# Spreading the load and hi/lo split of the first SSM output-projection operand over the background GEMM steps

A Trainium2 kernel in Tile, reviewed for correctness before it was run.

## The reference

~~~python
import jax, jax.numpy as jnp
from jax import lax
import numpy as np
D_MODEL = 1024
BATCH = 1
SEQ = 1024
DEPTH = 1
N_META = 16
CONF_DIM = D_MODEL
CONF_KERNEL = 31
SSM_EXPAND = 2
D_INNER = SSM_EXPAND * D_MODEL
SSM_HEADDIM = 64
SSM_HEADS = D_INNER // SSM_HEADDIM
SSM_GROUPS = 4
HEADS_PER_GROUP = SSM_HEADS // SSM_GROUPS
D_STATE = 128
SSM_CONV = 7
CHUNK = 128
META_PAD = CHUNK - N_META
XBC_DIM = D_INNER + 2 * SSM_GROUPS * D_STATE
D_FF = -(-8 * D_MODEL // (3 * 256)) * 256
IN_SPLITS = (CONF_DIM, CONF_DIM, D_INNER, D_INNER, SSM_GROUPS * D_STATE, SSM_GROUPS * D_STATE,
             SSM_HEADS, SSM_HEADS, D_MODEL, D_MODEL)
IN_DIM = sum(IN_SPLITS)
EPS = 1e-6
kernel_name = "gated_conformer_bissd_hybrid_block"
def rmsnorm(x, g):
    xf = x.astype(jnp.float32)
    y = xf * lax.rsqrt(jnp.mean(xf * xf, axis=-1, keepdims=True) + EPS)
    return (y * g.astype(jnp.float32)).astype(x.dtype)
def layernorm(x, g, b):
    xf = x.astype(jnp.float32)
    mu = jnp.mean(xf, axis=-1, keepdims=True)
    var = jnp.mean(jnp.square(xf - mu), axis=-1, keepdims=True)
    y = (xf - mu) * lax.rsqrt(var + EPS)
    return (y * g.astype(jnp.float32) + b.astype(jnp.float32)).astype(x.dtype)
def gated_rmsnorm(y, z, w):
    shp = y.shape
    v = y.astype(jnp.float32) * jax.nn.silu(z.astype(jnp.float32))
    v = v.reshape(shp[:-1] + (SSM_GROUPS, shp[-1] // SSM_GROUPS))
    v = v * lax.rsqrt(jnp.mean(v * v, axis=-1, keepdims=True) + EPS)
    return (v.reshape(shp) * w.astype(jnp.float32)).astype(y.dtype)
def dwconv(x, w, b):
    k, c = w.shape
    half = (k - 1) // 2
    y = lax.conv_general_dilated(x, w[:, None, :].astype(x.dtype), window_strides=(1,),
                                 padding=[(half, half)], dimension_numbers=('NWC', 'WIO', 'NWC'),
                                 feature_group_count=c)
    return y + b
def segsum(v):
    t = v.shape[-1]
    vv = jnp.broadcast_to(v[..., :, None], v.shape + (t,))
    vv = jnp.where(jnp.tril(jnp.ones((t, t), dtype=bool), -1), vv, 0.0)
    s = jnp.cumsum(vv, axis=-2)
    return jnp.where(jnp.tril(jnp.ones((t, t), dtype=bool), 0), s, -jnp.inf)
def ssd_chunked(xh, dt, a, bm, cm):
    b, t, g, e, p = xh.shape
    n = bm.shape[-1]
    nc = t // CHUNK
    xdt = (xh * dt[..., None]).reshape(b, nc, CHUNK, g, e, p)
    adt = jnp.moveaxis((dt * a).reshape(b, nc, CHUNK, g, e), 2, -1)
    bc = bm.reshape(b, nc, CHUNK, g, n)
    cc = cm.reshape(b, nc, CHUNK, g, n)
    a_cum = jnp.cumsum(adt, axis=-1)
    lmat = jnp.exp(segsum(adt))
    cb = jnp.einsum('bclgn,bcsgn->bcgls', cc, bc)
    y_diag = jnp.einsum('bcgels,bcsgep->bclgep', cb[:, :, :, None] * lmat, xdt)
    decay_states = jnp.exp(a_cum[..., -1:] - a_cum)
    states = jnp.einsum('bclgn,bcgel,bclgep->bcgepn', bc, decay_states, xdt)
    tot = jnp.pad(a_cum[..., -1], ((0, 0), (1, 0), (0, 0), (0, 0)))
    decay_chunk = jnp.exp(segsum(jnp.moveaxis(tot, 1, -1)))
    states = jnp.concatenate([jnp.zeros_like(states[:, :1]), states], axis=1)
    states_in = jnp.einsum('bgezc,bcgepn->bzgepn', decay_chunk, states)[:, :-1]
    y_off = jnp.einsum('bclgn,bcgepn,bcgel->bclgep', cc, states_in, jnp.exp(a_cum))
    return (y_diag + y_off).reshape(b, t, g, e, p)
def pad_front(v):
    return jnp.pad(v, ((0, 0), (META_PAD, 0)) + ((0, 0),) * (v.ndim - 2))
def mixer_block(h, w_in, conv_dw_w, conv_dw_b, conv_ln_g, conv_ln_b, conv_out_w,
                ssm_conv_w, ssm_conv_b, dt_bias_f, dt_bias_b, a_log_f, a_log_b,
                ssm_d, ssm_norm_w, ssm_out_w, w_o):
    bsz, length, _ = h.shape
    offs = [int(o) for o in np.cumsum(IN_SPLITS)[:-1]]
    u = h @ w_in
    g_val, g_gate, z, xs, bs, cs, dtf, dtb, gate_conv, gate_ssm = jnp.split(u, offs, axis=-1)
    a = g_val * jax.nn.sigmoid(g_gate)
    a = dwconv(a, conv_dw_w, conv_dw_b)
    a = jax.nn.silu(layernorm(a, conv_ln_g, conv_ln_b))
    y_conv = a @ conv_out_w
    xbc = jax.nn.silu(dwconv(jnp.concatenate([xs, bs, cs], axis=-1), ssm_conv_w, ssm_conv_b))
    xs, bs, cs = jnp.split(xbc, [D_INNER, D_INNER + SSM_GROUPS * D_STATE], axis=-1)
    xh = xs.astype(jnp.float32).reshape(bsz, length, SSM_GROUPS, HEADS_PER_GROUP, SSM_HEADDIM)
    bm = bs.astype(jnp.float32).reshape(bsz, length, SSM_GROUPS, D_STATE)
    cm = cs.astype(jnp.float32).reshape(bsz, length, SSM_GROUPS, D_STATE)
    shp_dt = (bsz, length, SSM_GROUPS, HEADS_PER_GROUP)
    dt_f = jax.nn.softplus((dtf + dt_bias_f).astype(jnp.float32)).reshape(shp_dt)
    dt_b = jax.nn.softplus((dtb + dt_bias_b).astype(jnp.float32)).reshape(shp_dt)
    a_f = -jnp.exp(a_log_f.astype(jnp.float32)).reshape(SSM_GROUPS, HEADS_PER_GROUP)
    a_b = -jnp.exp(a_log_b.astype(jnp.float32)).reshape(SSM_GROUPS, HEADS_PER_GROUP)
    xp, bp, cp = pad_front(xh), pad_front(bm), pad_front(cm)
    dfp, dbp = pad_front(dt_f), pad_front(dt_b)
    rev = lambda v: jnp.flip(v, axis=1)
    y_fwd = ssd_chunked(xp, dfp, a_f, bp, cp)
    y_bwd = rev(ssd_chunked(rev(xp), rev(dbp), a_b, rev(bp), rev(cp)))
    d_skip = ssm_d.astype(jnp.float32).reshape(SSM_GROUPS, HEADS_PER_GROUP)[..., None]
    y = (y_fwd + y_bwd)[:, META_PAD:] + d_skip * xh
    y = y.reshape(bsz, length, D_INNER).astype(h.dtype)
    y_ssm = gated_rmsnorm(y, z, ssm_norm_w) @ ssm_out_w
    merged = jax.nn.sigmoid(gate_conv) * y_conv + jax.nn.sigmoid(gate_ssm) * y_ssm
    return merged @ w_o
def swiglu(h, w_gate, w_up, w_down):
    return (jax.nn.silu(h @ w_gate) * (h @ w_up)) @ w_down
def setup_inputs(seed: int = 0) -> dict:
    key = jax.random.key(seed)
    ks = jax.random.split(key, 24)
    f32 = jnp.float32
    nrm = lambda k, shp, s: jax.random.normal(k, shp, f32) * s
    dt0 = jnp.exp(jax.random.uniform(ks[12], (DEPTH, SSM_HEADS), f32) * (np.log(0.1) - np.log(0.001)) + np.log(0.001))
    dt1 = jnp.exp(jax.random.uniform(ks[13], (DEPTH, SSM_HEADS), f32) * (np.log(0.1) - np.log(0.001)) + np.log(0.001))
    inv_softplus = lambda d: d + jnp.log(-jnp.expm1(-d))
    return {
        "x": nrm(ks[0], (BATCH, SEQ, D_MODEL), 1.0),
        "meta_tokens": nrm(ks[1], (N_META, D_MODEL), 1.0),
        "norm_mix": 1.0 + nrm(ks[2], (DEPTH, D_MODEL), 0.02),
        "w_in": nrm(ks[3], (DEPTH, D_MODEL, IN_DIM), D_MODEL ** -0.5),
        "conv_dw_w": nrm(ks[4], (DEPTH, CONF_KERNEL, CONF_DIM), CONF_KERNEL ** -0.5),
        "conv_dw_b": nrm(ks[5], (DEPTH, CONF_DIM), 0.02),
        "conv_ln_g": 1.0 + nrm(ks[6], (DEPTH, CONF_DIM), 0.02),
        "conv_ln_b": nrm(ks[7], (DEPTH, CONF_DIM), 0.02),
        "conv_out_w": nrm(ks[8], (DEPTH, CONF_DIM, D_MODEL), CONF_DIM ** -0.5),
        "ssm_conv_w": nrm(ks[9], (DEPTH, SSM_CONV, XBC_DIM), SSM_CONV ** -0.5),
        "ssm_conv_b": nrm(ks[10], (DEPTH, XBC_DIM), 0.02),
        "dt_bias_f": inv_softplus(dt0),
        "dt_bias_b": inv_softplus(dt1),
        "a_log_f": jnp.log(jax.random.uniform(ks[14], (DEPTH, SSM_HEADS), f32, 1.0, 16.0)),
        "a_log_b": jnp.log(jax.random.uniform(ks[15], (DEPTH, SSM_HEADS), f32, 1.0, 16.0)),
        "ssm_d": 1.0 + nrm(ks[16], (DEPTH, SSM_HEADS), 0.02),
        "ssm_norm_w": 1.0 + nrm(ks[17], (DEPTH, D_INNER), 0.02),
        "ssm_out_w": nrm(ks[18], (DEPTH, D_INNER, D_MODEL), D_INNER ** -0.5),
        "w_o": nrm(ks[19], (DEPTH, D_MODEL, D_MODEL), D_MODEL ** -0.5),
        "norm_ffn": 1.0 + nrm(ks[20], (DEPTH, D_MODEL), 0.02),
        "w_gate": nrm(ks[21], (DEPTH, D_MODEL, D_FF), D_MODEL ** -0.5),
        "w_up": nrm(ks[22], (DEPTH, D_MODEL, D_FF), D_MODEL ** -0.5),
        "w_down": nrm(ks[23], (DEPTH, D_FF, D_MODEL), D_FF ** -0.5),
        "norm_final": 1.0 + nrm(ks[11], (D_MODEL,), 0.02),
    }
def reference(x, meta_tokens, norm_mix, w_in, conv_dw_w, conv_dw_b, conv_ln_g, conv_ln_b,
              conv_out_w, ssm_conv_w, ssm_conv_b, dt_bias_f, dt_bias_b, a_log_f, a_log_b,
              ssm_d, ssm_norm_w, ssm_out_w, w_o, norm_ffn, w_gate, w_up, w_down, norm_final):
    bsz = x.shape[0]
    meta = jnp.broadcast_to(meta_tokens[None].astype(x.dtype), (bsz, N_META, x.shape[-1]))
    hs = jnp.concatenate([meta, x], axis=1)
    for i in range(DEPTH):
        hn = rmsnorm(hs, norm_mix[i])
        hs = hs + mixer_block(hn, w_in[i], conv_dw_w[i], conv_dw_b[i], conv_ln_g[i], conv_ln_b[i],
                              conv_out_w[i], ssm_conv_w[i], ssm_conv_b[i], dt_bias_f[i], dt_bias_b[i],
                              a_log_f[i], a_log_b[i], ssm_d[i], ssm_norm_w[i], ssm_out_w[i], w_o[i])
        hs = hs + swiglu(rmsnorm(hs, norm_ffn[i]), w_gate[i], w_up[i], w_down[i])
    return rmsnorm(hs, norm_final)[:, N_META:]
_first_inputs = setup_inputs
def setup_inputs(seed=0):
    import zlib
    import numpy as np
    out = dict(_first_inputs(seed))
    spreads = {}
    factors = {'norm_mix': 3.213,
     'conv_dw_b': 4.818,
     'conv_ln_g': 7.409,
     'conv_ln_b': 8.0,
     'ssm_conv_b': 3.61,
     'ssm_d': 8.0,
     'ssm_norm_w': 5.601,
     'norm_ffn': 4.552,
     'norm_final': 2.826}
    for name, (base, spread) in spreads.items():
        noise = np.random.default_rng([zlib.crc32(name.encode()), seed]).standard_normal(out[name].shape)
        drawn = base * np.exp(spread * noise) if base else spread * noise
        out[name] = __import__('jax').numpy.asarray(drawn.astype(out[name].dtype))
    for name, factor in factors.items():
        out[name] = (out[name] * factor).astype(out[name].dtype)
    return out
_narrow_inputs = setup_inputs
def setup_inputs(seed=0):
    out = dict(_narrow_inputs(seed))
    wider = {'conv_ln_g': 3.25, 'conv_ln_b': 3.23, 'ssm_d': 12.0, 'ssm_norm_w': 3.2, 'norm_final': 3.18}
    for name, times in wider.items():
        mean = out[name].mean()
        out[name] = (mean + times * (out[name] - mean)).astype(out[name].dtype)
    return out
_drawn_inputs = setup_inputs
def setup_inputs(seed=0):
    import zlib
    import numpy as np
    out = dict(_drawn_inputs(seed))
    spreads = {}
    factors = {'ssm_d': 4.618}
    for name, (base, spread) in spreads.items():
        noise = np.random.default_rng([zlib.crc32(name.encode()), seed]).standard_normal(out[name].shape)
        drawn = base * np.exp(spread * noise) if base else spread * noise
        out[name] = __import__('jax').numpy.asarray(drawn.astype(out[name].dtype))
    for name, factor in factors.items():
        out[name] = (out[name] * factor).astype(out[name].dtype)
    return out
~~~

## The kernel before

This version passed the check below.

Parts that the change does not touch are left out, as marked.

~~~python
from contextlib import ExitStack
from itertools import cycle
import concourse.bass as bass
import concourse.tile as tile
from concourse import mybir
from concourse._compat import with_exitstack
F32 = mybir.dt.float32
F32R = mybir.dt.float32r
AF = mybir.ActivationFunctionType
ALU = mybir.AluOpType
PSUM = bass.MemoryType.PSUM
DRAM = bass.MemoryType.DRAM
P = 128
D = 1024
KC = D // P
T = 1024
NM = 16
TT = T + NM
NTT = T // P
NCH = NTT + 1
DI = 2048
G = 4
HG = 8
HD = 64
CG = HG * HD
NH = G * HG
FF = 2816
NFF = FF // P
KCONF = 31
KSSM = 7
NPC = 6
HDN = 0
DCN = 3
PARTS = (2, 5)
SEQ = "LsDbS0NO5t3e4Pb7eT1VCeM62b"
BGW = (0.15, 0.46, 0.29, 0.58, 1.05, 0.14, 0.62, 0.01)
BG0, BGI = 1.1, 4
ENG = dict(xw="g", xd="v", yy="g", ysz="v", sd="g")
BUFS = dict(xw=4, cc=3, vt=2, s_bl=2, gg=4, e=2, xt=2, btf=5)
LOA, LOB, LOC, LOD = "gg", "vv", "gv", "gv"
EPS = 1e-6
O_VAL, O_GATE, O_Z, O_XS, O_B, O_C, O_DT, O_GC, O_GS = 0, 1024, 2048, 4096, 6144, 6656, 7168, 7232, 8256
CH3 = ((0, 352), (352, 352), (704, 336))
HALF = ((0, 512), (512, 512))
def chunk_span(c):
    return (0, NM) if c == 0 else (NM + (c - 1) * P, P)
@with_exitstack
def tile_hybrid_block(
# ... lines 49 to 53 left out
):
    nc = tc.nc
    strict = [False]
    def follow(ins, last):
        if strict[0] and last[0] is not None:
            tc.add_manual_dep(ins.ins, last[0].ins.name,
                              mybir.DependencyInfo(mybir.DependencyClass.NoSync, mybir.DependencyReason.DATA),
                              reason="order")
        last[0] = ins
        return ins
    class InOrder:
        def __init__(self, eng):
            self.eng, self.last = eng, [None]
        def __getattr__(self, name):
            op = getattr(self.eng, name)
            return lambda *a, **k: follow(op(*a, **k), self.last)
    V, S, GP, PE, SP = InOrder(nc.vector), InOrder(nc.scalar), nc.gpsimd, nc.tensor, nc.sync
    x = x[0]
    out = out[0]
    dram = ctx.enter_context(tc.tile_pool(name="dram", bufs=1, space=DRAM))
    const = ctx.enter_context(tc.tile_pool(name="const", bufs=1))
    wts = ctx.enter_context(tc.tile_pool(name="wts", bufs=2))
    lead = ctx.enter_context(tc.tile_pool(name="lead", bufs=1, side="right"))
    lead.tile([P, 8], F32, name="lead")
    small = ctx.enter_context(tc.tile_pool(name="small", bufs=4))
    d_x = [dram.tile([P, 4, TT], F32, name=f"d_x{g}") for g in range(G)]
    d_b = [dram.tile([P, TT], F32, name=f"d_b{g}") for g in range(G)]
    d_c = [dram.tile([P, TT], F32, name=f"d_c{g}") for g in range(G)]
    d_xt = [dram.tile([NCH, P, CG], F32, name=f"d_xt{g}") for g in range(G)]
    d_bt = [dram.tile([NCH, P, P], F32, name=f"d_bt{g}") for g in range(G)]
    d_sb = [dram.tile([NCH, P, CG], F32, name=f"d_sb{g}") for g in range(G)]
    d_sz = [dram.tile([NTT, P, CG], F32, name=f"d_sz{g}") for g in range(G)]
    d_vn = [dram.tile([P, 4, T], F32, name=f"d_vn{g}") for g in range(G)]
    d_gc = dram.tile([KC, P, T], F32, name="d_gc")
    d_gs = dram.tile([KC, P, T], F32, name="d_gs")
    d_cs = dram.tile([P, T], F32, name="d_cs")
    d_p = dram.tile([KC, P, T], F32, name="d_p")
    d_a = dram.tile([KC, P, T], F32, name="d_a")
    ones = const.tile([P, P], F32, name="ones")
    GP.memset(ones, 1.0)
    nhalf = const.tile([P, 16], F32, name="nhalf")
    GP.memset(nhalf, -0.5)
    ident = const.tile([P, P], F32, name="ident")
    m_le = const.tile([P, P], F32R, name="m_le")
    m_ge = const.tile([P, P], F32R, name="m_ge")
    ones_r = const.tile([P, P], F32R, name="ones_r")
    GP.memset(ones_r.bitcast(F32), 1.0)
    u_gt = const.tile([P, P], F32R, name="u_gt")
    u_lt = const.tile([P, P], F32R, name="u_lt")
    def mask(dst, src, mult, step, op):
        GP.affine_select(out=dst, in_=src, pattern=[[step, P]], compare_op=op, fill=0.0, base=0,
                         channel_multiplier=mult)
    mask(ident, ones, 1, -1, ALU.is_equal)
# ... lines 107 to 109 left out
    mask(u_lt, ones, -1, 1, ALU.is_gt)
    def rstd_of(dst, ss, n, scale):
        GP.tensor_scalar(out=dst, in0=ss, scalar1=scale, scalar2=EPS, op0=ALU.mult, op1=ALU.add)
        GP.tensor_tensor(out=dst, in0=dst, in1=nhalf[:n, : dst.shape[-1]], op=ALU.pow)
    plan = []
    ready = []
    unsplit = []
    def load_w(view, lo):
        a, b = view.shape[1], view.shape[2]
        wh = wts.tile([P, 2048], F32R, name="wh", tag="wh")
        wl = wts.tile([P, 2048], F32R, name="wl", tag="wl")
# ... lines 121 to 123 left out
        for i in range(2):
            raw = wts.tile([P, 1024], F32, name="wraw", tag="wraw", bufs=2)
            r3 = raw[:, : st * b].rearrange("p (a b) -> p a b", b=b)
            SP.dma_start(out=r3, in_=view[:, i * st:(i + 1) * st, :])
            def split_w(r3=r3, sl=slice(i * st, (i + 1) * st), eng=V if lo[i] == "v" else GP):
                S.copy(out=h3[:, sl], in_=r3)
                eng.tensor_tensor(out=l3[:, sl], in0=r3, in1=h3[:, sl].bitcast(F32), op=ALU.subtract)
            if strict[0]:
                unsplit.append([3 + 2 * i, split_w])
            else:
                split_w()
        return h3, l3
    def split_due(n):
        for e_ in unsplit:
            e_[0] -= n
        while unsplit and unsplit[0][0] <= 0:
            unsplit.pop(0)[1]()
    def next_w(key):
        split_due(1000)
        while plan and len(ready) < 2:
            k, view, lo = plan.pop(0)
            ready.append((k, load_w(view, lo)))
        k, w = ready.pop(0)
        assert k == key, (k, key)
        return w
    def wview(w, c0, n):
        return w[:, c0:c0 + n].rearrange("(k p) n -> p k n", p=P)
    w_in0 = w_in[0]
    def add_plan(key, w, c0, lo, n=256):
        plan.append((key, wview(w, c0, n), lo))
    add_plan("dt", w_in0, O_DT, "gg", P)
    add_plan("z0", w_in0, O_Z, "gg")
    add_plan("z1", w_in0, O_Z + 256, "gg")
    AP = [(k.rstrip("0123456789"), int(k[-1])) for k in
# ... lines 158 to 161 left out
    BGP = [(k, i) for i in range(4) for k in ("gc", "gs")]
# ... lines 163 to 167 left out
    def plan_down(i):
        plan.append((f"wd{i}", w_down[0][256 * i:256 * i + 256, :].rearrange("(k p) n -> p k n", p=P), LOD))
    for i in range(NFF // 2):
        add_plan(f"wg{i}", w_gate[0], 256 * i, LOD)
# ... lines 172 to 180 left out
    def mm3_parts(ps, wh, wl, oph, opl, parts):
        K = len(wh)
# ... lines 183 to 190 left out
    NPR = 80
    pr = const.tile([P, NPR + 248 + 168], F32, name="pr")
    R_NM, R_NF, R_CB, R_LG, R_LB, R_SB, R_SN = 0, 8, 16, 24, 32, 40, 64
    R_CW, R_SW = NPR, NPR + 248
    dch = const.tile([P, 16], F32, name="dch")
    dtb = const.tile([2 * NH, 16], F32, name="dtb")[:, 0:1]
    psA_ctx = ExitStack()
    psA = psA_ctx.enter_context(tc.tile_pool(name="psA", bufs=1, space=PSUM))
    ps_now = [psA, dict(mm=6, tp=2)]
    def ps_mm():
        return ps_now[0].tile([P, 512], F32, name="mm", tag="mm", bufs=ps_now[1]["mm"])
    def ps_tp():
        return ps_now[0].tile([P, 512], F32, name="tp", tag="tp", bufs=ps_now[1]["tp"])
    def prm(r, i):
        return pr[:, r + i:r + i + 1]
    sc_ctx = ExitStack()
    sc = sc_ctx.enter_context(tc.tile_pool(name="ssd_const", bufs=1))
    hn_ctx = ExitStack()
    hnp = hn_ctx.enter_context(tc.tile_pool(name="hn", bufs=1, side="right"))
    hnh = [hnp.tile([P, TT], F32R, name=f"hnh{k}") for k in range(KC)]
    hnl = [hnp.tile([P, TT], F32R, name=f"hnl{k}") for k in range(KC)]
    def rms_stat(junk, src, n):
        ss = small.tile([P, 1], F32, name="ss")
        rs = small.tile([P, 1], F32, name="rs")
        S.activation(out=junk[:n], in_=src[:n], func=AF.Square, accum_out=ss[:n])
        rstd_of(rs[:n], ss[:n], n, 1.0 / D)
        return rs
    def rms_rows(dst, src, n):
        rs = rms_stat(dst, src, n)
# ... lines 220 to 228 left out
    def z_block(b, pool, ps_of, pool_w=2):
        wh, wl = next_w(f"z{b}")
        for i in range(NTT):
# ... lines 232 to 237 left out
            zt = pool.tile([P, 512], F32, name="w512", tag="w512", bufs=pool_w)[:, :256]
            S.activation(out=zt, in_=ps[:, :256], func=AF.Silu)
            S.dma_start(out=d_sz[b // 2][i, :, (b % 2) * 256:(b % 2 + 1) * 256], in_=zt)
            yield
    run = lambda gen: [None for _ in gen]
    dt = sc.tile([P, NCH, 2 * NH], F32, name="dt")
    adh = sc.tile([P, NCH, 2 * NH], F32R, name="adh")
    adl = sc.tile([P, NCH, 2 * NH], F32R, name="adl")
    ea = sc.tile([P, NCH, 2 * NH], F32, name="ea")
    wd = sc.tile([P, NCH, 2 * NH], F32, name="wd")
    dec = sc.tile([P, NCH, 2 * NH], F32, name="dec")
    F_, B_ = slice(0, NH), slice(NH, 2 * NH)
    dp_ctx = ExitStack()
    dp = dp_ctx.enter_context(tc.tile_pool(name="dtp", bufs=1))
    u = dp.tile([2 * NH, TT], F32, name="u")
    def dt_chain():
        adt = dp.tile([P, NCH, 2 * NH], F32, name="adt")
        al = dp.tile([P, 2 * NH], F32, name="al")
        SP.dma_start(out=al[:, F_], in_=a_log_f[0:1, :].broadcast_to([P, NH]))
        SP.dma_start(out=al[:, B_], in_=a_log_b[0:1, :].broadcast_to([P, NH]))
        S.activation(out=al, in_=al, func=AF.Exp)
        raw = dp.tile([P, NCH, 2 * NH], F32, name="raw")
        GP.memset(raw, 0.0)
        GP.memset(adt, 0.0)
        for grp in ((0,), tuple(range(1, 9))):
# ... lines 263 to 266 left out
            n = chunk_span(grp[0])[1]
            V.tensor_copy(out=raw[:n, grp[0]:grp[-1] + 1].rearrange("p c h -> p (c h)"), in_=ps[:n, :64 * len(grp)])
        q = dp.tile([P, NCH, 2 * NH], F32, name="q")
        z = dp.tile([P, NCH, 2 * NH], F32, name="zz")
        z2 = dp.tile([P, NCH, 2 * NH], F32, name="z2")
        V.scalar_tensor_tensor(out=q, in0=raw, scalar=-1.0, in1=raw, op0=ALU.mult, op1=ALU.max)
        S.activation(out=q, in_=q, func=AF.Exp, scale=-1.0)
        V.tensor_scalar(out=z, in0=q, scalar1=2.0, scalar2=None, op0=ALU.add)
        V.reciprocal(out=z, in_=z)
# ... lines 276 to 280 left out
        V.scalar_tensor_tensor(out=q, in0=q, scalar=1.0, in1=z, op0=ALU.add, op1=ALU.mult)
        V.tensor_scalar(out=raw, in0=raw, scalar1=0.0, scalar2=None, op0=ALU.max)
        V.scalar_tensor_tensor(out=dt, in0=q, scalar=2.0, in1=raw, op0=ALU.mult, op1=ALU.add)
        for n, c0, c1 in ((NM, 0, 1), (P, 1, NCH)):
            V.scalar_tensor_tensor(out=adt[:n, c0:c1], in0=dt[:n, c0:c1], scalar=-1.0,
                                   in1=al[:n].unsqueeze(1).broadcast_to([n, c1 - c0, 2 * NH]),
                                   op0=ALU.mult, op1=ALU.mult)
        S.copy(out=adh, in_=adt)
        V.tensor_tensor(out=adl, in0=adt, in1=adh.bitcast(F32), op=ALU.subtract)
    with tc.tile_pool(name="xload", bufs=2) as xl:
        xr = [xl.tile([P, D], F32, name=f"xr{c}", bufs=1) for c in range(NCH)]
        prow = xl
        def put_rows(name, n, parts, dst):
            t = prow.tile([P, P], F32, name=name, bufs=1)
# ... lines 295 to 315 left out
        def norm_cols(grp):
            xn = []
            for c in grp:
                n = chunk_span(c)[1]
                t = xl.tile([P, D], F32, name="xn", bufs=5)
                rms_rows(t, xr[c], n)
                xn.append(t)
            g0 = chunk_span(grp[0])[0]
            w = sum(chunk_span(c)[1] for c in grp)
            for k in range(KC):
                ps = ps_tp()
                for i, c in enumerate(grp):
                    t0, n = chunk_span(c)
                    PE.transpose(ps[:, t0 - g0:t0 - g0 + n], xn[i][:n, k * P:(k + 1) * P], ident[:n, :n])
                S.activation(out=hnh[k][:, g0:g0 + w], in_=ps[:, :w], func=AF.Copy, scale=prm(R_NM, k))
                V.scalar_tensor_tensor(out=hnl[k][:, g0:g0 + w], in0=ps[:, :w], scalar=prm(R_NM, k),
                                       in1=hnh[k][:, g0:g0 + w].bitcast(F32), op0=ALU.mult, op1=ALU.subtract)
                yield
        def dt_proj(grp):
# ... lines 335 to 340 left out
        for g, grp in enumerate(groups):
            dt_proj(grp)
            nc_ = norm_cols(groups[g + 1]) if g + 1 < len(groups) else iter(())
            for n_ in range(2):
                if n_ == HDN:
# ... lines 346 to 367 left out
    def decays():
        def sums(dst, dsl, m):
            ps = ps_tp()
            for i, a_ in enumerate((adh, adl)):
                PE.matmul(ps[:, :NCH * NH], lhsT=m, rhs=a_[:, :, dsl], start=(i == 0), stop=(i == 1))
            S.activation(out=dst[:, :, dsl], in_=ps[:, :NCH * NH].rearrange("p (c h) -> p c h", h=NH), func=AF.Exp)
        for dst, dsl, m in ((ea, F_, m_le), (ea, B_, m_ge), (wd, F_, u_gt), (wd, B_, u_lt), (dec, F_, ones_r)):
            sums(dst, dsl, m)
# ... lines 376 to 379 left out
    SPAN_R = ((NM, 512), (NM + 512, 512))
    psA_ctx.close()
    psB_ctx = ExitStack()
    psB = psB_ctx.enter_context(tc.tile_pool(name="psB", bufs=1, space=PSUM))
    ps_now[:] = [psB, dict(mm=4, tp=1)]
    cv_ctx = ExitStack()
    cv = cv_ctx.enter_context(tc.tile_pool(name="cv", bufs=2))
    csum = cv.tile([P, T], F32, name="csum", bufs=1)
    xps = [cv.tile([P, TT + 6], F32, name=f"xp{i}", bufs=1) for i in range(4)]
    aps = [cv.tile([P, TT + 15], F32, name=f"ap{i}", bufs=1) for i in range(2)]
# ... lines 390 to 396 left out
    def after(n, fn):
        later.append([n, fn])
    def tick():
        for e_ in later:
            e_[0] -= 1
        while later and later[0][0] <= 0:
            later.pop(0)[1]()
    def conv(out_, src, w, taps, n, bias, add=None):
        acc = psB.tile([P, 1536], F32, name="acc", tag="acc", bufs=1)[:, :n]
# ... lines 406 to 408 left out
        else:
            V.tensor_scalar(out=acc, in0=sl(0), scalar1=w(0), scalar2=bias, op0=ALU.mult, op1=ALU.add)
        for k in range(1, len(taps)):
            last = k == len(taps) - 1 and add is None
            V.scalar_tensor_tensor(out=out_ if last else acc, in0=sl(k), scalar=w(k), in1=acc,
                                   op0=ALU.mult, op1=ALU.add)
# ... lines 415 to 417 left out
    def conf_gate(b):
        w = next_w(f"g{b}")
        for j in range(2):
            sg = cv.tile([P, TT], F32, name="sg", bufs=2)
            for t0, n, ps in proj(*w, j, CH3):
                S.activation(out=sg[:, t0:t0 + n], in_=ps[:, :n], func=AF.Sigmoid)
            sgs.append(sg)
            tick()
    def conf_val(b):
        w = next_w(f"v{b}")
        for j in range(2):
            sg = sgs.pop(0)
            ap = next(rings["ap"])
            for t0, n, ps in proj(*w, j, CH3):
# ... lines 432 to 435 left out
    def conformer(i, ap):
        w = lambda k: pr[:, R_CW + k * 8 + i:R_CW + k * 8 + i + 1]
        part = None
        for k in range(KCONF - NPC, KCONF):
            src = ap[:, 1 + k:1 + k + T]
            t = cv.tile([P, T], F32, name="tap", bufs=5)
            if k < KCONF - 2:
                S.activation(out=t, in_=src, func=AF.Copy, scale=w(k))
            else:
                GP.tensor_scalar(out=t, in0=src, scalar1=w(k), scalar2=None, op0=ALU.mult)
# ... lines 446 to 448 left out
        acc = cv.tile([P, T], F32, name="cacc", bufs=2)
        conv(acc, ap, w, list(range(1, 1 + KCONF - NPC)), T, prm(R_CB, i), add=part)
        def done():
            SP.dma_start(out=d_a[i], in_=acc)
# ... lines 453 to 459 left out
    def ssm_tile(t, w, j, dst):
# ... lines 461 to 463 left out
        xa = cv.tile([P, TT], F32, name="xa", bufs=3)
        wk = lambda k: pr[:, R_SW + k * 24 + t:R_SW + k * 24 + t + 1]
        conv(xa, xp, wk, list(range(KSSM)), TT, None)
        def done():
            S.activation(out=xa, in_=xa, func=AF.Silu, bias=prm(R_SB, t))
            S.dma_start(out=dst, in_=xa)
        after(2, done)
        tick()
    def gate_block(key, b, dst, pool, ps_of, pool_w=2):
        w = next_w(f"{key}{b}")
        for j in range(2):
            for done in proj(*w, j, SPAN_R, ps_of):
# ... lines 476 to 479 left out
                gt = pool.tile([P, 512], F32, name="w512", tag="w512", bufs=pool_w)
# ... lines 481 to 490 left out
        for j in range(2):
            t = 2 * b + j
            ssm_tile(t, w, j, d_x[t // 4][:, t % 4, :])
    def z_in_turn(i):
        for n_, _ in enumerate(z_block(i, cv, ps_mm, 3)):
            if n_ % 4 == 3:
                tick()
    steps = {"g": conf_gate, "v": conf_val, "bc": bc_block, "x": xs_block, "z": z_in_turn}
    dc = decays()
    for n_, (k, i) in enumerate(AP):
        steps[k](i)
        if n_ > DCN:
            next(dc, None)
    while later:
        tick()
    cv_ctx.close()
    psB_ctx.close()
    psp = ctx.enter_context(tc.tile_pool(name="psp", bufs=1, space=PSUM))
    PSB = dict(mm=1, tp=2, yo=2, ss=1, yd=1, cb=1)
    ps_ring = cycle(("mm", "yo", "ss", "cb", "yo", "yd"))
    bg_ring = [cycle(("mm", "ss", "yd"))]
    def pb(tag):
        return psp.tile([P, 512], F32, name=tag, tag=tag, bufs=PSB[tag])
    def pc():
        return pb(next(ps_ring))
    sd_ctx = ExitStack()
    sd = sd_ctx.enter_context(tc.tile_pool(name="sd", bufs=2))
    opp_box = []
    def op_tile():
        h = opp_box[0].tile([P, 512], F32R, name="oph", tag="oph")
        l = opp_box[0].tile([P, 512], F32R, name="opl", tag="opl")
        return h, l
    def split(dst, src, lo_eng):
        S.copy(out=dst[0], in_=src)
        lo_eng.tensor_tensor(out=dst[1], in0=src, in1=dst[0].bitcast(F32), op=ALU.subtract)
    def load_vn(kh):
        op = []
        for hh in range(2):
            for k in range(KC):
                raw = wts.tile([P, 1024], F32, name="wraw", tag="wraw", bufs=2)[:, :512]
                SP.dma_start(out=raw, in_=d_vn[2 * kh + k // 4][:, k % 4, hh * 512:(hh + 1) * 512])
                h, l = op_tile()
                w = prm(R_SN, KC * kh + k)
                S.activation(out=h, in_=raw, func=AF.Copy, scale=w)
                V.scalar_tensor_tensor(out=l, in0=raw, scalar=w, in1=h.bitcast(F32), op0=ALU.mult, op1=ALU.subtract)
                op.append((h, l))
        return op
    def gemm(op, key, ps_of, parts=()):
        for b in range(4):
            wh, wl = next_w(f"{key}{b}")
            for hh in range(2):
                for j in range(2):
                    js = slice(j * P, (j + 1) * P)
                    ps = ps_of()
                    yield from mm3_parts(ps, [wh[:, k, js] for k in range(KC)], [wl[:, k, js] for k in range(KC)],
                                         [t[0] for t in op[hh * KC:(hh + 1) * KC]],
                                         [t[1] for t in op[hh * KC:(hh + 1) * KC]], parts)
                    yield 2 * b + j, hh, ps
    def background():
        for k, i in BGP:
            if k == "z":
                yield from z_block(i, sd, ps_bg, 2)
            else:
                yield from gate_block(k, i, d_gc if k == "gc" else d_gs, sd, ps_bg)
        hn_ctx.close()
        opp_box.append(ctx.enter_context(tc.tile_pool(name="ops", bufs=16, side="right")))
        op = load_vn(0)
        yield
        for done in gemm(op, "s0", ps_bg, PARTS):
            if done is None:
                yield
                continue
            i, hh, ps = done
            pt = sd.tile([P, 512], F32, name="w512", tag="w512", bufs=2)
            S.copy(out=pt, in_=ps)
            SP.dma_start(out=d_p[i, :, hh * 512:(hh + 1) * 512], in_=pt)
            yield
    ps_bg = lambda: pb(next(bg_ring[0]))
    bg = background()
    bg_acc = [0.0]
    strict[0] = True
    def step_bg(n):
        bg_acc[0] += n
        while bg_acc[0] >= 1:
            bg_acc[0] -= 1
            next(bg, None)
            split_due(1)
    def hbc(t, c, h0, nh, n, w):
        return t[:n, c, h0:h0 + nh].unsqueeze(2).broadcast_to([n, nh, w])
    v3 = lambda t, w=HD: t.rearrange("p (h w) -> p h w", w=w)
    def scaled_x(xt, c, h0, n):
        xw = sd.tile([P, CG], F32, name="xw", bufs=BUFS["xw"])
        (GP if ENG["xw"] == "g" else V).tensor_tensor(out=v3(xw[:n]), in0=v3(xt[:n]), in1=hbc(wd, c, h0, HG, n, HD), op=ALU.mult)
        return xw
    def split_over(t):
        h, l = sd.tile([P, CG], F32R, name="sbh", bufs=1), t.bitcast(F32R)
        S.copy(out=h, in_=t)
        V.tensor_tensor(out=l, in0=t, in1=h.bitcast(F32), op=ALU.subtract)
        return h, l
    def split_small(t):
        h, l = (sd.tile([P, P], F32R, name=n_, bufs=BUFS["cc"]) for n_ in ("cch", "ccl"))
        S.copy(out=h, in_=t)
        V.tensor_tensor(out=l, in0=t, in1=h.bitcast(F32), op=ALU.subtract)
        return h, l
    def state_step(s_old, bt, xw, c, h0, n, name):
        st = pb("yo")
        matmul(st, lhsT=bt[:n], rhs=xw[:n], start=True, stop=True)
        s_new = sd.tile([P, CG], F32, name=name)
        if s_old is None:
            V.tensor_copy(out=s_new, in_=st)
        else:
            (GP if ENG["sd"] == "g" else V).tensor_tensor(out=v3(s_new), in0=v3(s_old), in1=hbc(dec, c, h0, HG, P, HD), op=ALU.mult)
            V.tensor_tensor(out=s_new, in0=s_new, in1=st, op=ALU.add)
        return s_new
    def backward(g):
        hb = NH + g * HG
        s_b = None
        for c in range(NCH - 1, -1, -1):
            t0, n = chunk_span(c)
            xc = sd.tile([P, 4, P], F32, name="xc", bufs=3)
            SP.dma_start(out=xc[:, :, :n], in_=d_x[g][:, :, t0:t0 + n])
            bc = sd.tile([P, P], F32, name="bc")
# ... lines 613 to 616 left out
            xt = sd.tile([P, CG], F32, name="xt", bufs=BUFS["xt"])
# ... lines 618 to 622 left out
            bt = sd.tile([P, P], F32, name="bt", bufs=BUFS["btf"])
# ... lines 624 to 633 left out
    def first_state(g):
        xt = sd.tile([P, CG], F32, name="xt", bufs=BUFS["xt"])
        SP.dma_start(out=xt[:NM], in_=d_xt[g][0, :NM])
        bt = sd.tile([P, P], F32, name="bt", bufs=BUFS["btf"])
        SP.dma_start(out=bt[:NM], in_=d_bt[g][0, :NM])
        xw = scaled_x(xt, 0, g * HG, NM)
        def go():
            state[g] = state_step(None, bt, xw, 0, g * HG, NM, "s_f")
        return go
    class Chunk:
        def __init__(self, g, c):
            self.g, self.c = g, c
            self.hf, self.hb = g * HG, NH + g * HG
        def sel(self, dst, src, h0, back):
            GP.affine_select(out=dst, in_=hbc(src, self.c, h0, 4, P, P), pattern=[[0, 4], [-1 if back else 1, P]],
                             compare_op=ALU.is_ge, fill=0.0, base=0, channel_multiplier=1 if back else -1)
        def load(self):
            g, c = self.g, self.c
            self.first = first_state(g) if c == 1 else None
            t0 = chunk_span(c)[0]
            self.xt = sd.tile([P, CG], F32, name="xt", bufs=BUFS["xt"])
            SP.dma_start(out=self.xt, in_=d_xt[g][c])
            self.bt = sd.tile([P, P], F32, name="bt", bufs=BUFS["btf"])
            SP.dma_start(out=self.bt, in_=d_bt[g][c])
            bc = sd.tile([P, P], F32, name="bc")
            SP.dma_start(out=bc, in_=d_b[g][:, t0:t0 + P])
            self.cc = sd.tile([P, P], F32, name="cc", bufs=3)
# ... lines 661 to 669 left out
        def weigh(self, h4):
            gg = sd.tile([P, 4, P], F32, name="gg", bufs=BUFS["gg"])
            hs_ = lambda h0, h: dt[:, self.c, h0 + h4 + h:h0 + h4 + h + 1]
            for h in range(4):
                S.activation(out=gg[:, h], in_=self.cbf, func=AF.Copy, scale=hs_(self.hf, h))
            for h in range(4):
                V.scalar_tensor_tensor(out=gg[:, h], in0=self.cbb, scalar=hs_(self.hb, h), in1=gg[:, h],
                                       op0=ALU.mult, op1=ALU.add)
            self.gg.append(gg)
        def select(self, h4):
            self.sels = []
            if h4:
                self.weigh(h4)
            for src in (adh, adl):
                for back in (0, 1):
                    s_ = sd.tile([P, 4, P], F32R, name="sel", bufs=4)
                    self.sel(s_, src.bitcast(F32), (self.hb if back else self.hf) + h4, back)
                    self.sels.append(s_)
        def scores(self, h4):
            ss = pb("ss")
# ... lines 690 to 692 left out
            e = sd.tile([P, 4, P], F32, name="e", bufs=BUFS["e"])
            S.activation(out=e.rearrange("p h l -> p (h l)"), in_=ss, func=AF.Exp)
            V.tensor_tensor(out=e, in0=e, in1=self.gg[h4 // 4], op=ALU.mult)
            self.e.append(e)
        def outputs(self):
            g, c = self.g, self.c
# ... lines 699 to 701 left out
            xc = sd.tile([P, 4, P], F32, name="xc", bufs=3)
            SP.dma_start(out=xc, in_=d_x[g][:, :, t0:t0 + P])
            self.sz = sd.tile([P, CG], F32, name="sz", bufs=3)
            SP.dma_start(out=self.sz, in_=d_sz[g][c - 1])
            if c < NCH - 1:
                s_bl = sd.tile([P, CG], F32, name="s_bl", bufs=BUFS["s_bl"])
# ... lines 708 to 719 left out
        def off_diag(self):
            g, c, s_bl = self.g, self.c, self.s_bl
            self.y = sd.tile([P, CG], F32, name="y", bufs=3)
# ... lines 723 to 725 left out
            if c < NCH - 1:
# ... lines 727 to 729 left out
                y2 = sd.tile([P, CG], F32, name="y2", tag="vt", bufs=BUFS["vt"])
# ... lines 731 to 741 left out
        def squares(self):
            s1 = small.tile([P, 1], F32, name="ss")
            self.rs = small.tile([P, 1], F32, name="rs")
            S.activation(out=self.sz, in_=self.y, func=AF.Square, accum_out=s1)
            rstd_of(self.rs, s1, P, 1.0 / CG)
        def scale(self):
            S.activation(out=self.y, in_=self.y, func=AF.Copy, scale=self.rs)
        def store(self):
            g, i = self.g, self.c - 1
# ... lines 751 to 753 left out
            vt = sd.tile([P, 4, P], F32, name="vt", tag="vt", bufs=BUFS["vt"])
            S.copy(out=vt, in_=vps.rearrange("p (a l) -> p a l", l=P))
            SP.dma_start(out=d_vn[g][:, :, i * P:(i + 1) * P], in_=vt)
    step_bg(BGI)
    for n_, _ in enumerate(backward(0)):
# ... lines 759 to 762 left out
    NCK = len(chunks)
# ... lines 764 to 770 left out
    for f in range(NCK + 1):
# ... lines 772 to 778 left out
        work = dict(
            L=lambda: nxt and nxt.load(), s=lambda: nxt and nxt.select(0), S=lambda: nxt and nxt.scores(0),
            t=lambda: nxt and nxt.select(4), T=lambda: nxt and nxt.scores(4),
            D=lambda: cur and cur.outputs(), O=lambda: cur and cur.off_diag(), C=lambda: cur and cur.carry(),
            M=lambda: cur and cur.gated(), N=lambda: old and old.squares(), P=lambda: old and old.scale(),
            V=lambda: old and old.store(), b=ahead, e=extra)
# ... lines 785 to 795 left out
    mg = mg_ctx.enter_context(tc.tile_pool(name="mg", bufs=2))
    part = [mg.tile([P, T], F32, name=f"part{i}", bufs=1) for i in range(KC)]
    def gate(src, i, ts):
        gt = mg.tile([P, 512], F32, name="mgt", bufs=3)
        SP.dma_start(out=gt, in_=src[i, :, ts])
        S.activation(out=gt, in_=gt, func=AF.Sigmoid)
        return gt
    def halves(hh):
        return slice(hh * 512, hh * 512 + 512)
    ln = {}
    def ln_load(hh):
        cs = mg.tile([P, 512], F32, name="lcs", bufs=2)
        SP.dma_start(out=cs, in_=d_cs[:, halves(hh)])
        ln[hh] = (cs,)
    def ln_center(hh):
# ... lines 811 to 815 left out
        mean = mg.tile([P, 512], F32, name="mean", bufs=1)
        S.activation(out=mean, in_=ps, func=AF.Copy, scale=1.0 / D)
        ca = []
        for i in range(KC):
            t = mg.tile([P, 512], F32, name="lnt", bufs=16)
            SP.dma_start(out=t, in_=d_a[i, :, ts])
            V.tensor_tensor(out=t, in0=t, in1=mean, op=ALU.subtract)
            sq = mg.tile([P, 512], F32, name="sq", bufs=2)
            S.activation(out=sq, in_=t, func=AF.Square)
            if i == 0:
                GP.tensor_copy(out=cs, in_=sq)
            else:
                GP.tensor_tensor(out=cs, in0=cs, in1=sq, op=ALU.add)
            ca.append(t)
        ln[hh] = cs, ca
    def ln_stats(hh):
        cs = ln[hh][0]
        ps2 = pb("tp")
        for m in range(4):
            PE.matmul(ps2[:, m:m + 1], lhsT=cs[:, m * P:(m + 1) * P], rhs=ones[:, 0:1], start=True, stop=True)
        ss = small.tile([P, 4], F32, name="lnss")
        V.tensor_copy(out=ss, in_=ps2[:, :4])
        rs = small.tile([P, 4], F32, name="lnrs")
        rstd_of(rs, ss, P, 1.0 / D)
        ln[hh] += (rs,)
    def ln_apply(hh):
        _, ca, rs = ln[hh]
        ps3 = pb("tp")
        for m in range(4):
            PE.matmul(ps3[:, m * P:(m + 1) * P], lhsT=rs[:, m:m + 1].broadcast_to([P, P]), rhs=ident,
                      start=True, stop=True)
        for i in range(KC):
            V.tensor_tensor(out=ca[i], in0=ca[i], in1=ps3, op=ALU.mult)
            S.activation(out=ca[i], in_=ca[i], func=AF.Silu, scale=prm(R_LG, i), bias=prm(R_LB, i))
    def ln_split(hh):
        res = []
        for t in ln[hh][1]:
            o = op_tile()
            split(o, t, V)
            res.append(o)
        return res
    LN_STEPS = {1: (ln_load, 0), 2: (ln_center, 0), 3: (ln_load, 1), 4: (ln_center, 1), 5: (ln_stats, 0), 7: (ln_apply, 0), 9: (ln_stats, 1), 15: (ln_apply, 1)}
    op = load_vn(1)
    for n_, (i, hh, ps) in enumerate(gemm(op, "s1", pc)):
        ts = halves(hh)
        gt = gate(d_gs, i, ts)
        p0 = mg.tile([P, 512], F32, name="p0", bufs=2)
        SP.dma_start(out=p0, in_=d_p[i, :, ts])
        V.tensor_tensor(out=p0, in0=ps, in1=p0, op=ALU.add)
        V.tensor_tensor(out=part[i][:, ts], in0=p0, in1=gt, op=ALU.mult)
        if n_ in LN_STEPS:
            LN_STEPS[n_][0](LN_STEPS[n_][1])
    op = ln_split(0) + ln_split(1)
    for i, hh, ps in gemm(op, "c", pc):
        ts = halves(hh)
        gt = gate(d_gc, i, ts)
        V.tensor_tensor(out=gt, in0=ps, in1=gt, op=ALU.mult)
        V.tensor_tensor(out=part[i][:, ts], in0=part[i][:, ts], in1=gt, op=ALU.add)
    mop = []
    for hh in range(2):
        for i in range(KC):
            t = op_tile()
            split(t, part[i][:, halves(hh)], V)
            mop.append(t)
    mg_ctx.close()
    hsp = ctx.enter_context(tc.tile_pool(name="hs", bufs=1))
    hs = [hsp.tile([P, D], F32, name=f"hs{i}") for i in range(NTT)]
    for i in range(NTT):
        SP.dma_start(out=hs[i], in_=x[i * P:(i + 1) * P])
    h2 = [None] * (2 * KC)
    xn = [None] * NTT
    ffp = ctx.enter_context(tc.tile_pool(name="ffp", bufs=2))
    def row_tile():
        return ffp.tile([P, D], F32, name="act", tag="act", bufs=8)
    todo = []
    def norm2_rows(i, added):
        if i:
            with tc.issue_after(added.ins):
                V.tensor_scalar(out=xn[i - 1][0], in0=hs[i - 1], scalar1=xn[i - 1][1], scalar2=None, op0=ALU.mult)
# ... lines 895 to 897 left out
    def norm2_cols(half, k):
        ps = pb("tp")
        for i in range(4):
            PE.transpose(ps[:, i * P:(i + 1) * P], xn[4 * half + i][0][:, k * P:(k + 1) * P], ident)
        hi, lo = h2[half * KC + k] = op_tile()
        S.activation(out=hi, in_=ps, func=AF.Copy, scale=prm(R_NF, k))
        V.scalar_tensor_tensor(out=lo, in0=ps, scalar=prm(R_NF, k), in1=hi.bitcast(F32),
                               op0=ALU.mult, op1=ALU.subtract)
    for b in range(4):
        wh, wl = next_w(f"o{b}")
        for i in range(NTT):
# ... lines 909 to 912 left out
            for k in range(KC):
# ... lines 914 to 917 left out
                if todo and k % 2:
                    norm2_cols(0, todo.pop(0))
            o = hs[i][:, 256 * b:256 * b + 256]
            added = V.tensor_tensor(out=o, in0=o, in1=ps[:, :256], op=ALU.add)
# ... lines 922 to 925 left out
    def gate_up(s):
        res = [[row_tile().bitcast(F32R) for _ in range(2)] for _ in range(2)]
        sgs = []
        for key in ("wg", "wu"):
            wh, wl = next_w(f"{key}{s}")
            for hh in range(2):
                ts = halves(hh)
                for j in range(2):
# ... lines 934 to 938 left out
                    if todo:
                        with tc.issue_after(last_mm[0].ins):
                            while todo:
                                norm2_cols(1, todo.pop(0))
                    if key == "wg":
                        sg = ffp.tile([P, 512], F32, name="fsg", bufs=6)
                        S.activation(out=sg, in_=ps, func=AF.Silu)
                        sgs.append(sg)
                        continue
                    sg = sgs.pop(0)
                    ah, al_ = res[j]
                    V.tensor_tensor(out=sg, in0=ps, in1=sg, op=ALU.mult)
                    S.copy(out=ah[:, ts], in_=sg)
                    V.tensor_tensor(out=al_[:, ts], in0=sg, in1=ah[:, ts].bitcast(F32), op=ALU.subtract)
        return res
    def down(s, res, after=None):
        wh, wl = next_w(f"wd{s}")
# ... lines 956 to 966 left out
    nf = ffp.tile([P, D], F32, name="nf", bufs=1)
    SP.dma_start(out=nf, in_=norm_final.unsqueeze(0).broadcast_to([P, D]))
    sums, late = {}, []
    def final_norm(i, ts, added):
        ss = sums[i, ts.start] = small.tile([P, 1], F32, name="ss")
        o = ffp.tile([P, 512], F32, name="fsg", bufs=6)
        S.activation(out=o, in_=hs[i][:, ts], func=AF.Square, accum_out=ss)
        last = i == NTT - 1
        if last:
            if ts.start == 0:
                sums[i] = wts.tile([P, D], F32, name="wraw", tag="wraw", bufs=2)
            added = V.tensor_tensor(out=sums[i][:, ts], in0=hs[i][:, ts], in1=nf[:, ts], op=ALU.mult)
        if ts.start == 0:
            return
        rs = small.tile([P, 1], F32, name="rs")
        GP.tensor_tensor(out=rs, in0=sums[i, 0], in1=ss, op=ALU.add)
        rstd_of(rs, rs, P, 1.0 / D)
        if late:
            j, r_ = late.pop()
            with tc.issue_after(added.ins):
                V.scalar_tensor_tensor(out=hs[j], in0=hs[j], scalar=r_, in1=nf, op0=ALU.mult, op1=ALU.mult)
            SP.dma_start(out=out[j * P:(j + 1) * P], in_=hs[j])
        late.append((i, rs))
        if last:
            for (t0, n), q in zip(HALF, (SP, S)):
# ... lines 992 to 994 left out
                else:
                    S.activation(out=h_, in_=h_, func=AF.Copy, scale=rs)
                q.dma_start(out=out[i * P:(i + 1) * P, t0:t0 + n], in_=h_)
    prev = None
# ... lines 999 to 1004 left out
_INS = ['x', 'meta_tokens', 'norm_mix', 'w_in', 'conv_dw_w', 'conv_dw_b', 'conv_ln_g', 'conv_ln_b', 'conv_out_w',
        'ssm_conv_w', 'ssm_conv_b', 'dt_bias_f', 'dt_bias_b', 'a_log_f', 'a_log_b', 'ssm_d', 'ssm_norm_w', 'ssm_out_w',
        'w_o', 'norm_ffn', 'w_gate', 'w_up', 'w_down', 'norm_final']
_OUTS = [((1, 1024, 1024), 'float32')]
def kernel(**inputs):
# ... lines 1010 to 1016 left out
    for name in _INS:
        a = _np.ascontiguousarray(inputs[name])
        arrays[f"in_{name}_dram"] = a
        args.append(nc.dram_tensor(f"in_{name}_dram", a.shape, _mybir.dt.from_np(a.dtype), kind="ExternalInput").ap())
    for i, (shape, dtype) in enumerate(_OUTS):
        dt = _mybir.dt.from_np(_np.dtype(dtype))
        args.append(nc.dram_tensor(f"out_{i}_dram", shape, dt, kind="ExternalOutput").ap())
    with _tile.TileContext(nc) as tc:
        tile_hybrid_block(tc, *args)
    r = _run(nc, [arrays], core_ids=[0])
    got = tuple(r.results[0][f"out_{i}_dram"] for i in range(len(_OUTS)))
    return got[0]
~~~

## The change

The sixteen operand tiles that feed the `s0` half of the SSM output projection used to be loaded, scaled and split in one burst before the background GEMM began. The change reserves all sixteen hi/lo pairs up front and returns one `fill` closure per pair. The background then issues three fills before the GEMM and three more at each of its steps, so ScalarE and VectorE work is spread among the scan's own instructions. The `s1` half keeps its old behaviour by running every fill at once.

~~~diff
--- before.py
+++ after.py
@@ -523,19 +523,22 @@
     def split(dst, src, lo_eng):
         S.copy(out=dst[0], in_=src)
         lo_eng.tensor_tensor(out=dst[1], in0=src, in1=dst[0].bitcast(F32), op=ALU.subtract)
     def load_vn(kh):
-        op = []
+        op, fills = [], []
         for hh in range(2):
             for k in range(KC):
-                raw = wts.tile([P, 1024], F32, name="wraw", tag="wraw", bufs=2)[:, :512]
-                SP.dma_start(out=raw, in_=d_vn[2 * kh + k // 4][:, k % 4, hh * 512:(hh + 1) * 512])
-                h, l = op_tile()
-                w = prm(R_SN, KC * kh + k)
-                S.activation(out=h, in_=raw, func=AF.Copy, scale=w)
-                V.scalar_tensor_tensor(out=l, in0=raw, scalar=w, in1=h.bitcast(F32), op0=ALU.mult, op1=ALU.subtract)
-                op.append((h, l))
-        return op
+                def fill(hh=hh, k=k, i=len(op)):
+                    raw = wts.tile([P, 1024], F32, name="wraw", tag="wraw", bufs=2)[:, :512]
+                    SP.dma_start(out=raw, in_=d_vn[2 * kh + k // 4][:, k % 4, hh * 512:(hh + 1) * 512])
+                    h, l = op[i]
+                    w = prm(R_SN, KC * kh + k)
+                    S.activation(out=h, in_=raw, func=AF.Copy, scale=w)
+                    V.scalar_tensor_tensor(out=l, in0=raw, scalar=w, in1=h.bitcast(F32), op0=ALU.mult,
+                                           op1=ALU.subtract)
+                op.append(op_tile())
+                fills.append(fill)
+        return op, fills
     def gemm(op, key, ps_of, parts=()):
         for b in range(4):
             wh, wl = next_w(f"{key}{b}")
             for hh in range(2):
@@ -553,11 +556,17 @@
             else:
                 yield from gate_block(k, i, d_gc if k == "gc" else d_gs, sd, ps_bg)
         hn_ctx.close()
         opp_box.append(ctx.enter_context(tc.tile_pool(name="ops", bufs=16, side="right")))
-        op = load_vn(0)
+        op, fills = load_vn(0)
         yield
+        def fill3():
+            for _ in range(3):
+                if fills:
+                    fills.pop(0)()
+        fill3()
         for done in gemm(op, "s0", ps_bg, PARTS):
+            fill3()
             if done is None:
                 yield
                 continue
             i, hh, ps = done
@@ -854,9 +863,11 @@
             split(o, t, V)
             res.append(o)
         return res
     LN_STEPS = {1: (ln_load, 0), 2: (ln_center, 0), 3: (ln_load, 1), 4: (ln_center, 1), 5: (ln_stats, 0), 7: (ln_apply, 0), 9: (ln_stats, 1), 15: (ln_apply, 1)}
-    op = load_vn(1)
+    op, fills = load_vn(1)
+    for fill in fills:
+        fill()
     for n_, (i, hh, ps) in enumerate(gemm(op, "s1", pc)):
         ts = halves(hh)
         gt = gate(d_gs, i, ts)
         p0 = mg.tile([P, 512], F32, name="p0", bufs=2)
~~~

## The check

The check is the build for the chip, then a run in the instruction-level simulator with its race detector on. The run must end, and the outputs must be finite and agree with the reference within bounds. The ways it can end:

A. it passes
B. a data race: two accesses to the same memory (SBUF, PSUM or DRAM) that nothing orders, a PSUM bank conflict among them
C. a semaphore race: a wait that different increments can meet, or an increment or clear that is not ordered with a wait and can change what the wait sees
D. deadlock or hang: instructions wait on each other for ever, whether the build finds the cycle, the simulator stops, or the run times out
E. NaN or inf turns up in an output or on the way
F. wrong values: finite, but they differ from the reference by more than the check allows
G. a read of memory that was never written or still holds another tile's data, or an access out of bounds
H. the build refuses the kernel: no space, an operand or instruction that the hardware rules do not allow, or a check of the builder such as low-precision accumulation
I. the chip stops the program with an error

## The review, before the run

**Coverage of the operands.** `PARTS = (2, 5)` with K = 8 cuts the first accumulation group into three runs of k. Three fills precede the GEMM, and `fill3()` runs at each item that `gemm` yields.
- The first run touches at most op[0..2], and 0..2 are filled by then.
- The second touches at most op[5], and 3..5 are filled.
- The third touches at most op[7], and 6..8 are filled.
- The j = 1 group reuses op[0..7]. The hh = 1 groups need op[8..15], which are all filled by the fifth call inside the loop.

No matmul is issued ahead of its fill. The late-binding risk is closed by the defaults `hh=hh, k=k, i=len(op)`, and `i` is taken before the append.

**Operand slots.** The `ops` pool has `bufs=16` per tag and sixteen pairs are made. A slot is given at first write, and fills run in index order. This is safe for both halves.

**load_vn(1).** All fills run at once before `gemm`, so the emitted instructions and their order match the old code apart from the early `tile()` calls. This is safe.

**d_vn.** The reads only move later than before, and Tile tracks the DRAM tile. This is safe.

**Numerics.** The same activation and subtract are used, so values are unchanged.

**The wraw ring.** This place deserves the least trust. `fill` takes `wts.tile(..., tag="wraw", bufs=2)`, and `load_w` uses the same two slots for weight staging. Under `strict[0]`, `load_w` issues only the DMAs. It defers the readers with `unsplit.append([3 + 2 * i, split_w])`. Those readers come later from `split_due(1)`, called after each `next(bg, None)`, or from `split_due(1000)` in `next_w`.

The old code issued all sixteen loads before `gemm`, at a point where the pending splits of the prefetched `s00` had already drained. The new code interleaves fills with the prefetch:

1. Fills 0..2 are issued.
2. `gemm` calls `next_w("s00")`. That flushes old splits, then `while plan and len(ready) < 2` prefetches the next block, `s01`. Its two halves A and B are DMAed into both wraw slots, leaving `unsplit = [[3, A], [5, B]]`.
3. The first run of matmuls yields None, and `fill3()` issues fills 3..5 before control returns to `step_bg`. Fill 3 needs a third wraw tile, C.
4. `split_due(1)` brings the counts to 2 and 4. The second item issues fills 6..8 and leaves 1 and 3. The third issues fills 9..11, and only then does A's `split_w` come out. B's comes after the fifth item, when fill 15 has also been issued.

C's DMA needs a slot from A or B. A is released only after its `S.copy(out=h3[:, sl], in_=r3)`. `S` is `InOrder` and strict, so `follow` makes that copy depend on the previous ScalarE instruction in the code. The chain therefore contains fill 3's `S.activation(out=h, in_=raw, ...)`, which waits for C's DMA.

The cycle is: C's DMA → release of A → `S.copy` of A → `S.activation` of C → C's DMA. B cannot break it, because its copy comes still later in the same chain. Both slots are held, since each half is st·b = 4·256 = 1024 columns, one full wraw tile.

An escape would need strict mode to be off when `s01` is loaded, or no prefetch. `strict[0] = True` is set before the first `step_bg`. The background's step budget also appears to place `s0` inside the chunk loop, although part of that loop is not shown. Tile should find the slot cycle when it schedules the kernel, before the simulator starts.

Chances: A 8%, B 1%, C 1%, D 85%, E 0.5%, F 1%, G 1.5%, H 2%, I 0%.

Forecast: D.

## The result

The version deadlocked.

~~~text
DeadlockException: Deadlock detected!
Tile xc_11001 (needed by I-11002, InstDMACopy from kernel.py::712) is waiting for a slot of tag 'xc' (without tag= or offset=, a tile's tag is its name) of pool 'sd' (bufs=3); all of that tag's slots are held by xc_10547, xc_10791, xc_10813.
Tile cc_11164 (needed by I-11165, InstDMACopy from kernel.py::670) is waiting for a slot of tag 'cc' (without tag= or offset=, a tile's tag is its name) of pool 'sd' (bufs=3); all of that tag's slots are held by cc_10520, cc_10764, cc_10974.
Tile sz_11193 (needed by I-11194, InstDMACopy from kernel.py::714) is waiting for a slot of tag 'sz' (without tag= or offset=, a tile's tag is its name) of pool 'sd' (bufs=3); all of that tag's slots are held by sz_10549, sz_10793, sz_11003.
Tile s_bl_11195 (needed by I-11196, InstDMACopy from kernel.py::717) is waiting for a slot of tag 's_bl' (without tag= or offset=, a tile's tag is its name) of pool 'sd' (bufs=2); all of that tag's slots are held by s_bl_10795, s_bl_11005.
Tile bc_10972 (needed by I-10973, InstDMACopy from kernel.py::668) is waiting for a slot of tag 'bc' (without tag= or offset=, a tile's tag is its name) of pool 'sd' (bufs=2); all of that tag's slots are held by bc_10762, bc_10815.
Tile sel_10858 (needed by I-10859, InstTensorScalarAffineSelect from kernel.py::657) is waiting for a slot of tag 'sel' (without tag= or offset=, a tile's tag is its name) of pool 'sd' (bufs=4); all of that tag's slots are held by sel_10783, sel_10785, sel_10787, sel_10789.
Tile wraw_10683 (needed by I-10684, InstDMACopy from kernel.py::532) is waiting for a slot of tag 'wraw' (without tag= or offset=, a tile's tag is its name) of pool 'wts' (bufs=2); all of that tag's slots are held by wraw_10672, wraw_10674.
If the tiles on a line above must be live at the same time, raise bufs= for their tag or give some of them another tag.
  line 1035, in kernel: with _tile.TileContext(nc) as tc:
~~~

## The repair

A later version passed the same check. Against the failing version:

~~~diff
--- before.py
+++ after.py
@@ -556,18 +556,19 @@
             else:
                 yield from gate_block(k, i, d_gc if k == "gc" else d_gs, sd, ps_bg)
         hn_ctx.close()
         opp_box.append(ctx.enter_context(tc.tile_pool(name="ops", bufs=16, side="right")))
         op, fills = load_vn(0)
         yield
         def fill3():
             for _ in range(3):
                 if fills:
+                    split_due(1000)
                     fills.pop(0)()
         fill3()
         for done in gemm(op, "s0", ps_bg, PARTS):
             fill3()
             if done is None:
                 yield
                 continue
             i, hh, ps = done
             pt = sd.tile([P, 512], F32, name="w512", tag="w512", bufs=2)
~~~

## Why

**The cause.** The weight loader and the operand loader share one ring of two slots, `tag="wraw", bufs=2`. The change put wraw tiles of one between the writes and the reads of the other.

Under `strict[0]`, `load_w` issues only the DMAs of its two halves. Their readers are put off by `unsplit.append([3 + 2 * i, split_w])` and come out later, in `split_due`. Each `fill` takes a wraw tile of its own.

**Code order in the failing version:**
1. `fill3()` before the GEMM issues fills 0 to 2, each with its readers directly behind its DMA.
2. `gemm` calls `next_w("s00")`. It flushes old splits and prefetches the next block of `plan`, so halves A and B take the two slots. Their counts are 3 and 5.
3. The first run of matmuls yields, and the loop calls `fill3()`. Fill 3 asks for a third wraw tile.
4. `split_due(1)` runs only after each `next(bg, None)`. The counts go to 2 and 4, then 1 and 3, then 0 and 2. A's `split_w` therefore follows fill 11 in the code, and B's follows fill 15.

**The cycle.** The holders A and B stand before fill 3 in the code, but their readers stand after it. Fill 3's DMA waits for A or B to be released. A's release needs `S.copy(out=h3[:, sl], in_=r3)`. `S` is an `InOrder` wrapper, so `follow` ties that copy behind every earlier `S` instruction issued since strict mode was set. Fill 3's `S.activation(out=h, in_=raw, ...)` is among them, and it waits for fill 3's DMA. B's copy stands later still in the same chain.

**The message agrees.** `kernel.py::532`, counted from the hunk header, is the fill's `SP.dma_start`. Tiles and instructions share one counter (`xc_11001`, `I-11002`). Two fills in a row would put their wraw tiles four numbers apart, and so would two halves split at once: tile, DMA, two readers.

The holders `wraw_10672` and `wraw_10674` are two apart. That is tile, DMA, tile, which is the deferred `load_w`, so strict mode was on.

From 10676 to 10682 there are seven numbers. They fit one PSUM tile and six matmuls for k = 0 and 1, which makes `wraw_10683` fill 3. The body of `mm3_parts` is left out, so this is a fit and not a proof.

The waiting tiles in the other six lines (`xc`, `cc`, `sz`, `s_bl`, `bc`, `sel`) all have higher numbers than 10683. The repair changes none of those rings and the later version passed, so they are consequences of the blocked chain. Raising their `bufs`, as the message offers, would not open the wraw cycle (not run).

**The repair.** Its one added line, `split_due(1000)` before `fills.pop(0)()`, drives every pending count below zero and emits all deferred splits. At fill 3 the readers of A and B now come ahead of the third wraw tile in the code, so the `S` chain runs A, B, fill 3. This removes the cycle by changing the order and does not merely silence a check. Calls that find `unsplit` empty do nothing. Because the line sits under `if fills:`, weight blocks loaded after the last fill keep their deferral.

The `load_vn(1)` call site needed no repair.

**Not settled.** The evidence does not give the prefetched block's name (`s01` if `plan` lists the blocks in order), the step of the chunk loop in which this happened, or the time cost of the earlier splits. By the code order, a third wraw slot would let fills 3 to 11 pass through it one after another while A and B hold theirs, at 4 KiB more per partition. Whether that fits and passes is open (not run).

## On a chip

Nothing would reach a chip, because the exception is raised as the kernel leaves `_tile.TileContext(nc)` during the build, before any program exists. If the same order were fixed by hand with semaphores, it would be an unsatisfiable set of waits, which the Trainium skill's page "Debugging Trainium Hangs" lists as a cause of kernel hangs (not run).

## The review in hindsight

The review was right. The deciding step was to place the deferred readers in code order against the new fills: counts of 3 and 5, lowered by one per background step, put A's `split_w` behind fill 11 and B's behind fill 15. Adding the in-order `S` chain closed the loop: "C's DMA → release of A → `S.copy` of A → `S.activation` of C → C's DMA".

One supporting reason carries no weight. "Both slots are held, since each half is st·b = 4·256 = 1024 columns, one full wraw tile" ties the holding to the width. A slot is held per tile, whatever part of it is used. The fill itself takes a whole `[P, 1024]` tile and uses `[:, :512]`. The conclusion does not change.

The review also named two escapes, strict mode being off when the block was loaded and no prefetch. It cited the printed `strict[0] = True` ahead of the first `step_bg` against the first, and the two-number spacing of the holders later excluded both.

## What to carry to other kernels

When a burst of loads is spread out, list every other user of its buffer tag, and check where in the code the readers of each held slot now stand. A slot whose reader is deferred must not have a later tile of the same tag asked for first, if an in-order chain ties that reader behind the later tile's own reader and no other slot of the ring can come free before it. Draining the deferred readers before taking the slot cured it here. In a message with many waiting tags, the waiter with the lowest number was the place to begin.
